# Deferred write-back of the FFN left operands, later allocation of the second residual tiles, and a reshaped load look-ahead at the start of the down projection

A Trainium2 kernel in Tile, reviewed for correctness before it was run.

## The reference

~~~python
import math
import jax, jax.numpy as jnp
from jax import lax
import numpy as np
D_MODEL = 1024
BATCH = 1
SEQ = 1024
DEPTH = 1
CHUNK = 64
HEAD_DIM = 64
N_HEADS_A = 8
N_HEADS_B = 8
WIDTH_A = N_HEADS_A * HEAD_DIM
WIDTH_B = N_HEADS_B * HEAD_DIM
LEFT_CHUNKS = 8
BAND = (LEFT_CHUNKS + 1) * CHUNK
REL_CLIP = 256
N_REL = 2 * REL_CLIP + 1
SB_BLOCK = 128
D_FF = -(-8 * D_MODEL // (3 * 256)) * 256
IN_COLS = 3 * WIDTH_A + 3 * WIDTH_B + 2 * D_MODEL
DEEPNORM_ALPHA = (2 * DEPTH) ** 0.25
DEEPNORM_BETA = (8 * DEPTH) ** -0.25
LN_EPS = 1e-5
kernel_name = "hybrid_chunk_relbias_stickbreaking_deepnorm"
def layer_norm(x, g, b):
    xf = x.astype(jnp.float32)
    mu = jnp.mean(xf, axis=-1, keepdims=True)
    var = jnp.mean(jnp.square(xf - mu), axis=-1, keepdims=True)
    y = (xf - mu) * lax.rsqrt(var + LN_EPS) * g.astype(jnp.float32) + b.astype(jnp.float32)
    return y.astype(x.dtype)
def chunk_band_attention(q, k, v, rel_bias):
    B, S, H, dh = q.shape
    nc = S // CHUNK
    qc = q.reshape(B, nc, CHUNK, H, dh)
    pad = ((0, 0), (LEFT_CHUNKS * CHUNK, 0), (0, 0), (0, 0))
    kp = jnp.pad(k, pad).reshape(B, nc + LEFT_CHUNKS, CHUNK, H, dh)
    vp = jnp.pad(v, pad).reshape(B, nc + LEFT_CHUNKS, CHUNK, H, dh)
    kb = jnp.concatenate([kp[:, j:j + nc] for j in range(LEFT_CHUNKS + 1)], axis=2)
    vb = jnp.concatenate([vp[:, j:j + nc] for j in range(LEFT_CHUNKS + 1)], axis=2)
    scores = jnp.einsum('bcqhd,bckhd->bhcqk', qc, kb).astype(jnp.float32) / math.sqrt(dh)
    i = jnp.arange(CHUNK)[:, None]
    p = jnp.arange(BAND)[None, :]
    dist = LEFT_CHUNKS * CHUNK + i - p
    idx = jnp.clip(dist, -REL_CLIP, REL_CLIP) + REL_CLIP
    bias = rel_bias.astype(jnp.float32)[:, idx]
    valid = (jnp.arange(nc)[:, None] + jnp.arange(BAND)[None, :] // CHUNK - LEFT_CHUNKS) >= 0
    scores = scores + bias[None, :, None, :, :]
    scores = jnp.where(valid[None, None, :, None, :], scores, -jnp.inf)
    probs = jax.nn.softmax(scores, axis=-1).astype(v.dtype)
    out = jnp.einsum('bhcqk,bckhd->bcqhd', probs, vb)
    return out.reshape(B, S, H * dh)
def stick_breaking_attention(q, k, v):
    B, S, H, dh = q.shape
    nb = S // SB_BLOCK
    scale = 1.0 / math.sqrt(dh)
    qb = q.reshape(B, nb, SB_BLOCK, H, dh).transpose(1, 0, 2, 3, 4)
    key_pos = jnp.arange(S)
    def one_block(args):
        q_blk, blk = args
        z = jnp.einsum('bqhd,bshd->bhqs', q_blk, k).astype(jnp.float32) * scale
        t = blk * SB_BLOCK + jnp.arange(SB_BLOCK)
        causal = (key_pos[None, :] < t[:, None])[None, None]
        log_keep = jnp.where(causal, jax.nn.log_sigmoid(-z), 0.0)
        suffix = lax.cumsum(log_keep, axis=3, reverse=True) - log_keep
        log_w = jnp.where(causal, jax.nn.log_sigmoid(z) + suffix, -jnp.inf)
        w = jnp.exp(log_w).astype(v.dtype)
        return jnp.einsum('bhqs,bshd->bqhd', w, v)
    out = lax.map(one_block, (qb, jnp.arange(nb)))
    return out.transpose(1, 0, 2, 3, 4).reshape(B, S, H * dh)
def setup_inputs(seed: int = 0) -> dict:
    key = jax.random.key(seed)
    ks = jax.random.split(key, 16)
    D = D_MODEL
    x = jax.random.normal(ks[0], (BATCH, SEQ, D), jnp.float32)
    w_in = jax.random.normal(ks[1], (DEPTH, D, IN_COLS), jnp.float32) * D ** -0.5
    col_scale = jnp.concatenate([
        jnp.ones((2 * WIDTH_A,)), jnp.full((WIDTH_A,), DEEPNORM_BETA),
        jnp.ones((2 * WIDTH_B,)), jnp.full((WIDTH_B,), DEEPNORM_BETA),
        jnp.ones((2 * D,))]).astype(jnp.float32)
    w_in = w_in * col_scale
    b_gate = 0.01 * jax.random.normal(ks[2], (DEPTH, 2 * D), jnp.float32)
    rel_bias = 0.1 * jax.random.normal(ks[3], (DEPTH, N_HEADS_A, N_REL), jnp.float32)
    w_proj_a = jax.random.normal(ks[4], (DEPTH, WIDTH_A, D), jnp.float32) * WIDTH_A ** -0.5
    w_proj_b = jax.random.normal(ks[5], (DEPTH, WIDTH_B, D), jnp.float32) * WIDTH_B ** -0.5
    w_out = jax.random.normal(ks[6], (DEPTH, D, D), jnp.float32) * (D ** -0.5 * DEEPNORM_BETA)
    ln1_g = 1.0 + 0.02 * jax.random.normal(ks[7], (DEPTH, D), jnp.float32)
    ln1_b = 0.02 * jax.random.normal(ks[8], (DEPTH, D), jnp.float32)
    w_ffn_in = jax.random.normal(ks[9], (DEPTH, D, 2 * D_FF), jnp.float32) * D ** -0.5
    w_ffn_out = jax.random.normal(ks[10], (DEPTH, D_FF, D), jnp.float32) * (D_FF ** -0.5 * DEEPNORM_BETA)
    ln2_g = 1.0 + 0.02 * jax.random.normal(ks[11], (DEPTH, D), jnp.float32)
    ln2_b = 0.02 * jax.random.normal(ks[12], (DEPTH, D), jnp.float32)
    return {"x": x, "w_in": w_in, "b_gate": b_gate, "rel_bias": rel_bias,
            "w_proj_a": w_proj_a, "w_proj_b": w_proj_b, "w_out": w_out,
            "ln1_g": ln1_g, "ln1_b": ln1_b, "w_ffn_in": w_ffn_in,
            "w_ffn_out": w_ffn_out, "ln2_g": ln2_g, "ln2_b": ln2_b}
def reference(x, w_in, b_gate, rel_bias, w_proj_a, w_proj_b, w_out,
              ln1_g, ln1_b, w_ffn_in, w_ffn_out, ln2_g, ln2_b):
    B, S, D = x.shape
    split_pts = np.cumsum([WIDTH_A, WIDTH_A, WIDTH_A, WIDTH_B, WIDTH_B, WIDTH_B, D]).tolist()
    for l in range(DEPTH):
        h = x @ w_in[l]
        qa, ka, va, qb, kb, vb, ga, gb = jnp.split(h, split_pts, axis=-1)
        heads_a = lambda t: t.reshape(B, S, N_HEADS_A, HEAD_DIM)
        heads_b = lambda t: t.reshape(B, S, N_HEADS_B, HEAD_DIM)
        y_a = chunk_band_attention(heads_a(qa), heads_a(ka), heads_a(va), rel_bias[l]) @ w_proj_a[l]
        y_b = stick_breaking_attention(heads_b(qb), heads_b(kb), heads_b(vb)) @ w_proj_b[l]
        gate_a = jax.nn.sigmoid(ga + b_gate[l, :D])
        gate_b = jax.nn.sigmoid(gb + b_gate[l, D:])
        mix = (gate_a * y_a + gate_b * y_b) @ w_out[l]
        x = layer_norm(DEEPNORM_ALPHA * x + mix, ln1_g[l], ln1_b[l])
        gu = x @ w_ffn_in[l]
        g, u = jnp.split(gu, 2, axis=-1)
        ffn = (jax.nn.silu(g) * u) @ w_ffn_out[l]
        x = layer_norm(DEEPNORM_ALPHA * x + ffn, ln2_g[l], ln2_b[l])
    return x
_drawn_inputs = setup_inputs
def setup_inputs(seed=0):
    import zlib
    import numpy as np
    out = dict(_drawn_inputs(seed))
    spreads = {}
    factors = {'b_gate': 64.0,
     'rel_bias': 8.0,
     'w_proj_a': 3.309,
     'ln1_g': 2.749,
     'ln1_b': 2.86,
     'ln2_g': 7.991,
     'ln2_b': 8.159}
    for name, (base, spread) in spreads.items():
        noise = np.random.default_rng([zlib.crc32(name.encode()), seed]).standard_normal(out[name].shape)
        drawn = base * np.exp(spread * noise) if base else spread * noise
        out[name] = __import__('jax').numpy.asarray(drawn.astype(out[name].dtype))
    for name, factor in factors.items():
        out[name] = (out[name] * factor).astype(out[name].dtype)
    return out
~~~

## The kernel before

This version passed the check below.

~~~python
from contextlib import ExitStack
import numpy as np
import concourse.bacc as _bacc
import concourse.bass as bass
import concourse.tile as tile
from concourse import bass_utils, mybir
from concourse.masks import make_identity
from concourse._compat import with_exitstack
F32 = mybir.dt.float32
F32R = mybir.dt.float32r
AF = mybir.ActivationFunctionType
ALU = mybir.AluOpType
PSUM = bass.MemoryType.PSUM
DRAM = bass.MemoryType.DRAM
P = 128
S = 1024
D = 1024
KT = D // P
DH = 64
N_PAIR = 4
N_REL = 513
D_FF = 2816
NF = D_FF // P
NP2 = NF // 2
ORDER = (5, 1, 3, 6, 2, 7, 4)
ALPHA = 2.0 ** 0.25
EPS = 1e-5
BIG = 1e30
HW = 512
LO, HI = slice(0, HW), slice(HW, 2 * HW)
LAG = 2
LEAD = (5, 6, 6, 7, 8, 8, 9, 10, 10, 11, 12, 13)
FILL = (30.0, 66.0)
SLOTS = dict(bw=9, pt=4, yt=3, qs=2, kh=2, kl=2, v=2, gt=3, kp=4, op=8, xt=16)
BANKS = dict(mm=2, sc=2, tr=3, pv=1)
@with_exitstack
def hybrid_trunk_kernel(ctx: ExitStack, tc, x, xt, w_in, b_gate, rel_bias, w_proj,
                        w_out, ln1_g, ln1_b, w_ffn_in, w_ffn_out, ln2_g, ln2_b, out):
    nc = tc.nc
    cst = ctx.enter_context(tc.tile_pool(name="cst", bufs=1))
    sml = ctx.enter_context(tc.tile_pool(name="sml", bufs=4))
    ps = ctx.enter_context(tc.tile_pool(name="ps", bufs=1, space=PSUM))
    dr = ctx.enter_context(tc.tile_pool(name="dr", bufs=1, space=DRAM))
    pool = ctx.enter_context(tc.tile_pool(name="slots", bufs=1))
    def slot(tag, name, dtype=F32):
        return pool.tile([P, 1024], dtype, tag=tag, name=name, bufs=SLOTS[tag])
    turn_of = {}
    def cycle(tags, name, dtype=F32):
        turn_of[tags] = turn_of.get(tags, -1) + 1
        return slot(tags[turn_of[tags] % len(tags)], name, dtype)
    QKV = ("qs", "kh", "kl", "v")
    def bank(tag, name):
        return ps.tile([P, HW], F32, tag=tag, name=name, bufs=BANKS[tag])
    def dram(name, n):
        return [dr.tile([P, 1024], F32, name=f"{name}{i}") for i in range(n)]
    mm = nc.tensor.matmul
    tr = nc.tensor.transpose
    dma = nc.sync.dma_start
    ident = cst.tile([P, P], F32, name="ident")
    make_identity(nc, ident)
    neghalf = cst.tile([P, 1], F32, name="neghalf")
    nc.gpsimd.memset(neghalf, -0.5)
    bg = cst.tile([P, 16], F32, name="bg")
    q_dr = [dr.tile([2 * P, S], F32, name=f"q_dr{i}") for i in range(8)]
    k_dr = [dr.tile([2 * P, S], F32, name=f"k_dr{i}") for i in range(8)]
    v_dr = dram("v_dr", 16)
    y_dr = dram("y_dr", 8)
    g_dr = dram("g_dr", 16)
    m_dr = dram("m_dr", 8)
    x1_dr = dram("x1_dr", 8)
    left_dr = {(p, i): dr.tile([P, 1024 if p == 4 else HW], F32, name=f"left_dr{p}_{i}")
               for i in range(NP2) for p in ORDER}
    rel_dr = dr.tile([8, 896], F32, name="rel_dr")
    def split(dst_h, dst_l, src):
        nc.scalar.copy(dst_h, src)
        nc.vector.tensor_tensor(dst_l, src, dst_h.bitcast(F32), ALU.subtract)
    def mm3(acc, pairs):
        n = len(pairs)
        i = 0
        for lh, ll, rh, rl in pairs:
            mm(acc, lh, rh, start=(i == 0), stop=False)
            mm(acc, lh, rl, start=False, stop=False)
            i += 1
            mm(acc, ll, rh, start=False, stop=(i == n))
    def prep_left(W, nm, src, tag="op"):
        L = W["L"] = slot("gt", f"wL{nm}")
        dma(L, src)
        W["hl"] = split_w(L, f"wl{nm}", tag)
    def split_w(raw, nm, tag):
        h = slot(tag, f"{nm}h", F32R)
        l = slot(tag, f"{nm}l", F32R)
        split(h, l, raw)
        return h, l
    def prep_right(W, nm, src, tag, tag_a=None):
        sub = ALU.subtract
        L = W["L"]
        R = W["R"] = slot("gt", f"wR{nm}")
        dma(R, src)
        ta = slot("kp", f"ta{nm}")
        tb = slot("kp", f"tb{nm}")
        nc.vector.tensor_tensor(ta[:, LO], R[:, LO], L[:, LO], sub)
        nc.vector.tensor_tensor(tb[:, LO], R[:, HI], ta[:, LO], sub)
        nc.vector.tensor_tensor(tb[:, HI], L[:, HI], tb[:, LO], sub)
        W["hb"] = split_w(tb, f"wb{nm}", tag)
        nc.vector.tensor_tensor(ta[:, HI], R[:, HI], R[:, LO], sub)
        W["ha"] = split_w(ta, f"wa{nm}", tag_a or tag)
    def prep_last(W, nm, tag):
        c = slot(tag, f"wc{nm}", F32R)
        split(c[:, LO], c[:, HI], W["R"][:, HI])
        W["c"] = c
    def product(acc, W, ops, p, first):
        if p == 3:
            wh, wl = W["c"][:, LO], W["c"][:, HI]
        else:
            key, half = {1: ("hl", LO), 2: ("hl", HI), 5: ("ha", LO), 7: ("ha", HI),
                         6: ("hb", LO), 4: ("hb", HI)}[p]
            wh, wl = W[key][0][:, half], W[key][1][:, half]
        for kt in range(4):
            ks = slice(kt * P, (kt + 1) * P)
            rh, rl = ops[p][kt]
            for i, (lw, rx) in enumerate(((wh, rh), (wh, rl), (wl, rh))):
                mm(acc, lw[:, ks], rx, start=(first and kt == i == 0),
                   stop=(kt == 3 and i == 2), skip_group_check=not first)
    def pair_steps(nm, W, ops, c, done, xtag="mm"):
        st = {}
        def begin(key, tag, p):
            st[key] = bank(tag, f"{key}{nm}")
            product(st[key], W, ops, p, True)
        def add(dst, src):
            nc.vector.tensor_tensor(dst, src, dst, ALU.add)
        def p1():
            begin("sx", xtag, 1)
            nc.scalar.copy(c("11"), st["sx"])
        def p2():
            begin("sy", "sc", 2)
            add(c("11"), st["sy"])
            done("11", None)
        def p6():
            product(st["sx"], W, ops, 6, False)
            nc.scalar.copy(c("12"), st["sx"])
        def p5():
            begin("sz", "sc", 5)
            nc.scalar.copy(c("22"), st["sz"])
        def p7():
            product(st["sx"], W, ops, 7, False)
            add(c("22"), st["sx"])
            done("22", None)
        def p3():
            product(st["sz"], W, ops, 3, False)
            add(c("12"), st["sz"])
            done("12", None)
        def p4():
            product(st["sx"], W, ops, 4, False)
            done("21", st["sx"])
        return [p1, p2, p6, p5, p7, p3, p4]
    work = []
    for br in range(2):
        for i in range(4):
            work.append(("qk", br * 4 + i, br * 12 + i, br * 12 + 4 + i))
            if i % 2:
                work.append(("v", br * 4 + i - 1, br * 12 + 8 + i - 1, br * 12 + 8 + i))
    N_GATE = 2
    work += [("g", j, 24 + j, 32 + j) for j in range(N_GATE)]
    Wa = [dict() for _ in work]
    def left(i):
        prep_left(Wa[i], f"p{i}", w_in[work[i][2]])
    def right(i):
        prep_right(Wa[i], f"p{i}", w_in[work[i][3]], "op")
        prep_last(Wa[i], f"p{i}", "kp")
    sops = {}
    s_tags = iter(["bw"] * 9 + ["pt"] * 4 + ["yt"] * 3)
    for kt in range(4):
        for nm in ("s24", "s13"):
            sops[nm, kt] = tuple(slot(next(s_tags), f"{nm}{p}{kt}", F32R) for p in "hl")
    order_k = [0, 4, 1, 5, 2, 6, 3, 7]
    xraw = [None] * KT
    for k in order_k:
        xraw[k] = cycle(QKV, f"xraw{k}")
    left(0)
    for k in order_k:
        dma(xraw[k][:, LO], xt[k * P:(k + 1) * P, LO])
    xh = [slot("xt", f"xh{k}", F32R) for k in range(KT)]
    xl = [slot("xt", f"xl{k}", F32R) for k in range(KT)]
    for k in order_k:
        split(xh[k][:, LO], xl[k][:, LO], xraw[k][:, LO])
    R0 = slot("gt", "wRp0")
    dma(R0, w_in[work[0][3]])
    Wa[0]["hr"] = split_w(R0, "wrp0", "op")
    for k in order_k[:2]:
        dma(xraw[k][:, HI], xt[k * P:(k + 1) * P, HI])
    left(1)
    for k in order_k[2:]:
        dma(xraw[k][:, HI], xt[k * P:(k + 1) * P, HI])
    for k in order_k:
        split(xh[k][:, HI], xl[k][:, HI], xraw[k][:, HI])
    for kt in range(4):
        a, b = xraw[kt], xraw[kt + 4]
        s13 = slot("kp", f"s13_{kt}")
        s24 = slot("kp", f"s24_{kt}")
        nc.vector.tensor_tensor(s13[:, LO], a[:, HI], b[:, HI], ALU.add)
        nc.vector.tensor_tensor(s24[:, LO], s13[:, LO], a[:, LO], ALU.subtract)
        nc.vector.tensor_tensor(s24[:, HI], b[:, LO], s24[:, LO], ALU.subtract)
        nc.vector.tensor_tensor(s13[:, HI], a[:, LO], a[:, HI], ALU.subtract)
        for src, nm in ((s24, "s24"), (s13, "s13")):
            split(*sops[nm, kt], src)
    def s_op(nm, half):
        return [tuple(t[:, half] for t in sops[nm, kt]) for kt in range(4)]
    ops_x = {1: [(xh[k][:, LO], xl[k][:, LO]) for k in range(4)],
             2: [(xh[k][:, LO], xl[k][:, LO]) for k in range(4, 8)],
             4: [(xh[k][:, HI], xl[k][:, HI]) for k in range(4, 8)],
             5: s_op("s13", LO), 7: s_op("s13", HI), 6: s_op("s24", LO), 3: s_op("s24", HI)}
    def small_inputs():
        rel_sb = cycle(QKV, "rel_sb")[0:8, 0:896]
        rel_in = cycle(QKV, "rel_in")[0:8, 0:N_REL]
        dma(rel_in, rel_bias)
        nc.vector.tensor_copy(rel_sb[:, 383:896], rel_in[:, ::-1])
        nc.vector.tensor_copy(rel_sb[:, 0:383], rel_in[:, 512:513].to_broadcast([8, 383]))
        dma(rel_dr, rel_sb)
        dma(bg, b_gate)
    def store_hl(d, hi, lo):
        for h in range(2):
            rows = slice(h * DH, (h + 1) * DH)
            dma(d[h * P:h * P + DH], hi[rows].bitcast(F32))
            dma(d[h * P + DH:(h + 1) * P], lo[rows])
    def project_plain(i):
        W, pair = Wa[i], work[i][1]
        accs = {}
        for half in (LO, HI):
            for side, key in enumerate(("hl", "hr")):
                tag = "pv" if side and half == HI else "tr"
                acc = accs[side, half.start] = bank(tag, f"plain{side}_{half.start}")
                wh, wl = W[key]
                mm3(acc, [(wh[:, k * P:(k + 1) * P], wl[:, k * P:(k + 1) * P],
                           xh[k][:, half], xl[k][:, half]) for k in (0, 4, 1, 5, 2, 6, 3, 7)])
        def take():
            for side, (scale, d) in enumerate(((-0.125, q_dr), (1.0, k_dr))):
                h = cycle(QKV, f"hi{side}_{i}", F32R)
                t = cycle(QKV, f"lo{side}_{i}")
                for half in (LO, HI):
                    acc = accs[side, half.start]
                    nc.scalar.activation(h[:, half], acc, AF.Copy, scale=scale)
                    nc.vector.scalar_tensor_tensor(t[:, half], acc, scale,
                                                   h[:, half].bitcast(F32),
                                                   ALU.mult, ALU.subtract)
                store_hl(d[pair], h, t)
        return take
    def project(i):
        kind, pair = work[i][:2]
        tl = {}
        def tile_of(side):
            if side not in tl:
                tl[side] = cycle(QKV, f"c{side}_{i}")
            return tl[side]
        def c(name):
            return tile_of(name[1])[:, (LO, HI)[int(name[0]) - 1]]
        def out_qk(side):
            scale = (-0.125 if pair < 4 else 0.125) if side == "1" else 1.0
            t = tl[side]
            h = cycle(QKV, f"hi{side}_{i}", F32R)
            nc.scalar.activation(h, t, AF.Copy, scale=scale)
            nc.vector.scalar_tensor_tensor(t, t, scale, h.bitcast(F32), ALU.mult, ALU.subtract)
            d = (q_dr, k_dr)[side == "2"]
            store_hl(d[pair], h, t)
        def out_v(side):
            pr = pair + int(side) - 1
            vs = [cycle(QKV, f"v{pr}_{h}", F32R).rearrange("p (t c) -> p t c", t=8)
                  for h in range(2)]
            for hf in range(2):
                tp = bank("tr", f"vtp{pr}_{hf}")
                for j in range(4):
                    o = hf * HW + j * P
                    tr(tp[:, j * P:(j + 1) * P], tl[side][:, o:o + P], ident)
                t3 = tp.rearrange("p (t c) -> p t c", t=4)
                ts_ = slice(4 * hf, 4 * hf + 4)
                for h in range(2):
                    split(vs[h][:, ts_, 0:DH], vs[h][:, ts_, DH:P],
                          t3[:, :, h * DH:(h + 1) * DH])
            for h in range(2):
                dma(v_dr[2 * pr + h].rearrange("p (t c) -> p t c", t=8), vs[h].bitcast(F32))
        def out_g(side):
            dma(g_dr[2 * pair + int(side) - 1], tl[side])
        out = dict(qk=out_qk, v=out_v, g=out_g)[kind]
        def done(name, acc):
            if name == "21":
                nc.scalar.copy(c("21"), acc)
                out("1")
            elif name == "12":
                out("2")
        return pair_steps(f"p{i}", Wa[i], ops_x, c, done)
    def run_pairs(steps, left, right, also=lambda i: None, first=2):
        n = len(steps)
        for j in range(first):
            steps[j][0]()
            steps[j][1]()
        for i in range(n):
            rest = steps[i][2:] if i < first else steps[i]
            for j, p in enumerate(rest):
                p()
                if j == 0 and i + 1 < n:
                    right(i + 1)
                if j == 1 and i + 2 < n:
                    left(i + 2)
            also(i)
    def load_w(srcs, name, raw, hl, lo_eng):
        r = raw(f"wr_{name}")
        hi = hl(f"wh_{name}", F32R)
        lo = hl(f"wl_{name}", F32R)
        srcs = srcs if isinstance(srcs, list) else [(slice(0, 1024), srcs)]
        for cs, src in srcs:
            dma(r[:, cs], src)
        nc.scalar.copy(hi, r)
        lo_eng.tensor_tensor(lo, r, hi.bitcast(F32), ALU.subtract)
        return hi, lo
    def of(tag):
        return lambda name, dtype=F32: slot(tag, name, dtype)
    def load_gate(i, lo_eng):
        return load_w(w_in[24 + (i % 2) * 8 + i // 2], f"g{i}", of("op"), of("op"), lo_eng)
    def gate(i, w):
        gt = slot("gt", f"gate{i}")
        for hf, cs in enumerate((LO, HI)):
            acc = bank("mm", f"gps{i}_{hf}")
            for k in range(KT):
                ks = slice(k * P, (k + 1) * P)
                for j, (lw, rx) in enumerate(((w[0], xh), (w[0], xl), (w[1], xh))):
                    mm(acc, lw[:, ks], rx[k][:, cs], start=(k == j == 0),
                       stop=(k == KT - 1 and j == 2))
                    yield 1.0
            nc.scalar.copy(gt[:, cs], acc)
        dma(g_dr[i], gt)
    left(2)
    take = project_plain(0)
    right(1)
    take()
    run_pairs([project(i) for i in range(1, len(work))], lambda i: left(i + 1) if i > 1 else None,
              lambda i: right(i + 1), lambda i: small_inputs() if i == 2 else None)
    first_gate = 2 * N_GATE
    first_w = load_gate(first_gate, nc.vector)
    def load_qk(hd):
        i, h = hd["i"], hd["h"]
        n = 2 * i + h
        q, k = (d[i][h * P:(h + 1) * P] for d in (q_dr, k_dr))
        for key, part in (("qs", None), ("kh", 0), ("kl", DH)):
            t = hd[key] = slot(key, f"{key}{n}", F32R)
            if part is None:
                dma(t.bitcast(F32), q)
            else:
                for half in (slice(0, DH), slice(DH, P)):
                    dma(t[half].bitcast(F32), k[part:part + DH])
        if hd["br"] == 0:
            hd["bias"] = rel_bias_tile(hd["n"])
    def load_v(hd):
        n = 2 * hd["i"] + hd["h"]
        t = slot("v", f"v{n}", F32R)
        dma(t.bitcast(F32), v_dr[n])
        hd["v"] = t.rearrange("p (t c) -> p t c", t=8)
    def scores(name, hd, b, c0, n):
        q = hd["qs"][:, b * P:(b + 1) * P]
        ksl = slice(b * P + c0, b * P + c0 + n)
        sc = bank("sc", name)
        mm(sc[:, 0:n], q, hd["kh"][:, ksl], start=True, stop=False)
        mm(sc[:, 0:n], q, hd["kl"][:, ksl], start=False, stop=True)
        return sc
    def weight_tiles(nm, g):
        if g == 0:
            return [slot("bw", f"w_{nm}_{i}") for i in range(4)]
        t = [slot("bw", f"w_{nm}_{i}") for i in range(2)]
        return [t[0][:, 0:512], t[0][:, 512:896], t[1][:, 0:256], t[1][:, 256:384]]
    def rel_bias_tile(head):
        braw = slot("kp", f"braw{head}")
        src = rel_dr[head:head + 1, 0:640]
        dma(braw[:, 0:640],
            bass.AP(tensor=src.tensor, offset=src.offset, ap=[[1, P], [1, 640]]))
        bias = slot("kp", f"bias{head}")
        nc.scalar.activation(bias[:, 0:640], braw[:, 0:640][:, ::-1], AF.Copy, scale=-1.0)
        nc.gpsimd.memset(bias[0:DH, 576:640], BIG)
        nc.gpsimd.memset(bias[DH:P, 0:DH], BIG)
        return bias
    def soft_block(hd, b, s):
        nm = f"a{hd['n']}_{b}"
        bias = hd["bias"]
        w = min(5, 8 - b) * P
        st = sml.tile([P, 4], F32, name=f"st_{nm}", tag="st", bufs=8)
        cuts = [(0, 320), (320, 320)] if w == 640 else [(0, w)]
        for i, (c0, n) in enumerate(cuts):
            sc = scores(f"sc_{nm}_{i}", hd, b, c0, n)
            nc.vector.tensor_tensor_reduce(
                out=s[:, c0:c0 + n], in0=sc[:, 0:n], in1=bias[:, c0:c0 + n],
                op0=ALU.add, op1=ALU.min, scale=1.0,
                scalar=(3.0e38 if i == 0 else st[:, 0:1]), accum_out=st[:, i:i + 1])
        m = len(cuts) - 1
        nc.scalar.activation(s[:, 0:w], s[:, 0:w], AF.Exp, bias=st[:, m:m + 1],
                             scale=-1.0, accum_out=st[:, 2:3])
        nc.vector.reciprocal(st[:, 3:4], st[:, 2:3])
        nc.gpsimd.tensor_scalar(s[:, 0:w], s[:, 0:w], st[:, 3:4], 0.0, ALU.mult, ALU.add)
    aside = []
    def ident_ps():
        if not aside:
            aside.append(bank("tr", "ident_ps"))
            nc.vector.memset(aside[0], 0.0)
            nc.vector.tensor_copy(aside[0][:, 0:P], ident)
        return aside[0]
    def stick_block(hd, b, be):
        nm = f"b{hd['n']}_{b}"
        w = (8 - b) * P
        kp = slot("kp", f"kp_{nm}")
        nc.gpsimd.memset(be[:, 0:1], 0.0)
        c1 = max((4 - b) * P, 320)
        cuts = [(0, c1), (c1, w - c1)] if b < 4 else [(0, w)]
        for c0, n in cuts:
            sc = scores(f"sc_{nm}_{c0}", hd, b, c0, n)
            e = c0 + n
            m0 = max(c0, 1)
            nc.scalar.activation(kp[:, c0:e], sc[:, 0:n], AF.Sigmoid, scale=-1.0)
            nc.scalar.activation(be[:, m0:e], sc[:, m0 - c0:n], AF.Sigmoid)
            if c0 == 0:
                nc.vector.tensor_tensor_scan(kp[:, 0:P], kp[:, 0:P], ident_ps()[:, 0:P], 0.0,
                                             ALU.mult, ALU.add)
            s0 = max(c0, P)
            if s0 < e:
                nc.vector.tensor_tensor_scan(kp[:, s0:e], kp[:, s0:e], ident_ps()[:, 0:e - s0],
                                             kp[:, s0 - 1:s0], ALU.mult, ALU.bypass)
            nc.gpsimd.tensor_tensor(be[:, m0:e], be[:, m0:e], kp[:, m0 - 1:e - 1], ALU.mult)
    def value_steps(hd, g, wt):
        br, h = hd["br"], hd["h"]
        reach = (4, 8)[br]
        q0 = 4 * g
        nm = f"{'ab'[br]}{hd['n']}_{g}"
        pv = []
        kbs = [4, 5, 6, 7, 3, 2, 1, 0] if g == 0 else [7, 6, 5, 4]
        steps = []
        for i, kb in enumerate(kbs):
            lo_q = max(q0, kb - reach)
            hi_q = min(q0 + 3, kb)
            n = (hi_q - lo_q + 1) * P
            pts = []
            def turn(kb=kb, lo_q=lo_q, hi_q=hi_q, n=n, pts=pts):
                tp = bank("tr", f"tp_{nm}_{kb}")
                for qb in range(lo_q, hi_q + 1):
                    tr(tp[:, (qb - lo_q) * P:(qb - lo_q + 1) * P],
                       wt[qb - q0][:, (kb - qb) * P:(kb - qb + 1) * P], ident)
                pt = slot("pt", f"pt_{nm}_{kb}", F32R)
                split(pt[:, 0:n], pt[:, HW:HW + n], tp[:, 0:n])
                pts.append(pt)
            def mult(i=i, kb=kb, lo_q=lo_q, n=n, pts=pts):
                v = hd["v"]
                if i == 0:
                    pv.append(bank("pv", f"pv_{nm}"))
                last = i == len(kbs) - 1
                cs = slice((lo_q - q0) * P, (lo_q - q0) * P + n)
                pt = pts[0]
                mm(pv[0][:, cs], v[:, kb, :], pt[:, 0:n], start=(i == 0), stop=False)
                mm(pv[0][:, cs], v[:, kb, :], pt[:, HW:HW + n], start=False, stop=last)
                if last:
                    yt = hd["yt"]()
                    r = slice(h * DH, (h + 1) * DH)
                    gs = slice(g * HW, (g + 1) * HW)
                    both, cs = (yt, gs) if h == 0 else (slot("yt", f"yv_{nm}"), LO)
                    nc.scalar.copy(both[:, cs], pv[0])
                    nc.vector.tensor_tensor(yt[r, gs], both[0:DH, cs], both[DH:P, cs], ALU.add)
                    if h == 1 and g == 1 and hd["i"] < 7:
                        dma(y_dr[hd["i"]], yt)
            steps.append((turn, mult, i == 0))
        return steps
    def fill_all():
        w = first_w
        for i in range(first_gate, 16):
            nxt = load_gate(i + 1, nc.gpsimd) if i < 15 else load_proj(0, 0, "op", nc.gpsimd)
            yield from gate(i, w)
            w = nxt
        for i in range(4):
            reload_y(i, nc.gpsimd)
        for cc in range(4):
            nxt = load_proj(0, cc + 1, "op", nc.gpsimd) if cc < 3 else None
            if cc < 3:
                reload_y(4 + cc, nc.gpsimd)
            for j in range(2):
                c = 2 * cc + j
                t = slot("gt", f"gA{c}")
                reload_gate(t, c, 0)
                for hf, cs in enumerate((LO, HI)):
                    acc = bank("mm", f"yAps{c}_{hf}")
                    for k in range(4):
                        ks = slice(j * HW + k * P, j * HW + (k + 1) * P)
                        for n, (lw, rx) in enumerate(((w[0], yh), (w[0], yl), (w[1], yh))):
                            mm(acc, lw[:, ks], rx[k][:, cs], start=(k == n == 0),
                               stop=(k == 3 and n == 2))
                            yield 1.0
                    nc.vector.tensor_tensor(t[:, cs], acc, t[:, cs], ALU.mult)
                if c < KEEP:
                    dma(m_dr[c], t)
                else:
                    kept[c] = t
            w = nxt
    def load_proj(br, cc, raw, eng):
        return load_w([(cs, w_proj[2 * cc + j][:, br * HW:(br + 1) * HW])
                       for j, cs in enumerate((LO, HI))], f"y{br}_{cc}", of(raw), of("op"), eng)
    KEEP, kept = 5, {}
    yh, yl = [None] * 8, [None] * 8
    def reload_y(i, eng):
        raw = slot("op", f"yraw{i}")
        dma(raw, y_dr[i])
        yh[i] = slot("xt", f"yh{i}", F32R)
        yl[i] = slot("xt", f"yl{i}", F32R)
        nc.scalar.copy(yh[i], raw)
        eng.tensor_tensor(yl[i], raw, yh[i].bitcast(F32), ALU.subtract)
    def reload_gate(t, c, br):
        dma(t, g_dr[2 * c + br])
        col = br * 8 + c
        nc.scalar.activation(t, t, AF.Sigmoid, bias=bg[:, col:col + 1])
    fill = fill_all()
    state = dict(t=0.0, done=False)
    def fill_until(t):
        while state["t"] < t and not state["done"]:
            try:
                state["t"] += next(fill)
            except StopIteration:
                state["done"] = True
    heads = []
    last_yt = []
    for i in range(8):
        ytile = []
        def yt_of(i=i, ytile=ytile):
            if not ytile:
                ytile.append(slot("yt", f"yt{i}"))
                last_yt[:] = ytile
            return ytile[0]
        for h in range(2):
            heads.append(dict(br=i // 4, h=h, n=(i % 4) * 2 + h, yt=yt_of, i=i))
    wunits, vsteps = [], []
    for hd in heads:
        for g in range(2):
            box = []
            for j in range(4):
                def unit(hd=hd, g=g, j=j, box=box):
                    if j == 0:
                        box.extend(weight_tiles(f"{'ab'[hd['br']]}{hd['n']}_{g}", g))
                    (soft_block, stick_block)[hd["br"]](hd, 4 * g + j, box[j])
                wunits.append(unit)
            for st in range(8 - 4 * g):
                vsteps.append((hd, g, st, box))
    wi = 0
    pend = []
    steps_of = {}
    nhead = 12
    goal = 0.0
    load_qk(heads[0])
    load_v(heads[0])
    for si, (hd, g, st, box) in enumerate(vsteps):
        hidx, pos = si // nhead, si % nhead
        if hidx < 15 and pos == 1:
            load_qk(heads[hidx + 1])
        if hidx < 15 and pos == 4:
            load_v(heads[hidx + 1])
        while wi < min(hidx * 8 + LEAD[pos], len(wunits)):
            wunits[wi]()
            wi += 1
        if st == 0:
            steps_of[(hidx, g)] = value_steps(hd, g, box)
        turn, mult, begins = steps_of[(hidx, g)][st]
        turn()
        last = goal
        goal += FILL[hd["br"]] / nhead
        fill_until(0.5 * (last + goal))
        pend.append((mult, begins))
        if len(pend) > LAG:
            m_, begins = pend.pop(0)
            if begins:
                fill_until(goal)
            m_()
        fill_until(goal)
    for m_, _ in pend:
        m_()
    yh[7], yl[7] = slot("xt", "yh7", F32R), slot("xt", "yl7", F32R)
    split(yh[7], yl[7], last_yt[0])
    fill_until(1e9)
    mh, ml = [], []
    for c in range(8):
        m_slot = of("bw") if c < 4 else lambda name, dtype: cycle(QKV, name, dtype)
        mh.append(m_slot(f"mh{c}", F32R))
        ml.append(m_slot(f"ml{c}", F32R))
    acc_t = [slot(tag, f"acc{tt}") for tt, tag in enumerate(["pt"] * 4 + ["yt"] * 3 + ["bw"])]
    for n, c in enumerate((6, 7, 5, 4, 0, 1, 2, 3)):
        if n % 2 == 0:
            w = load_proj(1, c // 2, "op", nc.vector)
        gB = slot("kp", f"gB{c}")
        reload_gate(gB, c, 1)
        if c in kept:
            mA = kept[c]
        else:
            mA = slot("op", f"mA{c}")
            dma(mA, m_dr[c])
        for hf, cs in enumerate((LO, HI)):
            acc = bank("sc", f"yBps{c}_{hf}")
            mm3(acc, [(w[0][:, ks], w[1][:, ks], yh[4 + k][:, cs], yl[4 + k][:, cs])
                      for k, ks in ((k, slice((c % 2) * HW + k * P, (c % 2) * HW + (k + 1) * P))
                                    for k in range(4))])
            nc.vector.tensor_tensor(gB[:, cs], acc, gB[:, cs], ALU.mult)
            nc.vector.tensor_tensor(mA[:, cs], gB[:, cs], mA[:, cs], ALU.add)
            split(mh[c][:, cs], ml[c][:, cs], mA[:, cs])
    def bcast(src, t):
        dma(t, bass.AP(tensor=src.tensor, offset=src.offset, ap=[[0, P], [1, D]]))
        return t
    def layer_norm(t, g, b, name, quick, done=lambda cs: None):
        st = sml.tile([P, 12], F32, name=f"bn_{name}", tag="bn")
        mv = sml.tile([P, 3], F32, name=f"mv_{name}", tag="mv")
        for hf in range(2):
            nc.vector.bn_stats(st[:, 6 * hf:6 * hf + 6], t[:, hf * HW:(hf + 1) * HW])
        nc.vector.bn_aggr(mv[:, 0:2], st)
        nc.vector.tensor_scalar(mv[:, 2:3], mv[:, 1:2], EPS, None, ALU.add)
        nc.gpsimd.tensor_tensor(mv[:, 2:3], mv[:, 2:3], neghalf, ALU.pow)
        nc.vector.scalar_tensor_tensor(t, t, mv[:, 0:1], g, ALU.subtract, ALU.mult)
        if quick:
            for cs in (LO, HI):
                nc.vector.scalar_tensor_tensor(t[:, cs], t[:, cs], mv[:, 2:3], b[:, cs],
                                               ALU.mult, ALU.add)
                done(cs)
        else:
            nc.scalar.activation(t, t, AF.Copy, scale=mv[:, 2:3])
            nc.gpsimd.tensor_tensor(t, t, b, ALU.add)
            done(slice(0, D))
    ops_1 = {p: [] for p in range(1, 8)}
    x1raw = []
    def x1_operands(hf, acc_t):
        for kt in range(4):
            tps = []
            for k in (kt, kt + 4):
                tp = bank("tr", f"x1ps{hf}_{k}")
                for j in range(4):
                    tr(tp[:, j * P:(j + 1) * P], acc_t[4 * hf + j][:, k * P:(k + 1) * P], ident)
                tps.append(tp)
            if hf == 0:
                raw = slot("op", f"x1raw{kt}")
                for i in range(2):
                    o = slot("xt", f"x1A1{i}_{kt}", F32R)
                    split(o[:, LO], o[:, HI], tps[i])
                    nc.scalar.copy(raw[:, (LO, HI)[i]], tps[i])
                    ops_1[1 + i].append((o[:, LO], o[:, HI]))
                x1raw.append(raw)
            else:
                raw = x1raw[kt]
                s13 = slot("kp", f"x1s13_{kt}")
                s24 = slot("kp", f"x1s24_{kt}")
                nc.scalar.copy(s13[:, LO], tps[1])
                nc.vector.tensor_tensor(s13[:, HI], raw[:, LO], tps[0], ALU.subtract)
                nc.vector.tensor_tensor(s13[:, LO], tps[0], s13[:, LO], ALU.add)
                o = slot("bw", f"x1A22_{kt}", F32R)
                split(o[:, LO], o[:, HI], tps[1])
                ops_1[4].append((o[:, LO], o[:, HI]))
                nc.vector.tensor_tensor(s24[:, LO], s13[:, LO], raw[:, LO], ALU.subtract)
                nc.vector.tensor_tensor(s24[:, HI], raw[:, HI], s24[:, LO], ALU.subtract)
                for src, pa, pb, tags in ((s24, 6, 3, ("xt",)), (s13, 5, 7, QKV)):
                    h = cycle(tags, f"x1S{pa}{pb}h_{kt}", F32R)
                    l = cycle(tags, f"x1S{pa}{pb}l_{kt}", F32R)
                    split(h, l, src)
                    ops_1[pa].append((h[:, LO], l[:, LO]))
                    ops_1[pb].append((h[:, HI], l[:, HI]))
    for tt in range(8):
        dma(acc_t[tt], x[tt * P:(tt + 1) * P, :])
    g1 = bcast(ln1_g, slot("kp", "ln1g"))
    b1 = bcast(ln1_b, slot("kp", "ln1b"))
    Wf = [dict() for _ in range(NF)]
    def left_f(f):
        prep_left(Wf[f], f"f{f}", w_ffn_in[f], "pt" if f == 2 else "op")
    def right_f(f):
        prep_right(Wf[f], f"f{f}", w_ffn_in[NF + f], ("bw", "pt")[f % 2],
                   "op" if f == 1 else None)
        if f:
            prep_last(Wf[f], f"f{f}", "op")
    h_of = {}
    def left_sums(i, t):
        ha, hb = h_of.pop(2 * i), h_of.pop(2 * i + 1)
        sa, sb = slot("op", f"sa{i}"), slot("op", f"sb{i}")
        tt = nc.gpsimd.tensor_tensor
        hi = t[:, LO].bitcast(F32R)
        nc.scalar.copy(hi, hb[:, HI])
        tt(sa[:, LO], ha[:, HI], hb[:, HI], ALU.add)
        tt(sb[:, LO], ha[:, LO], ha[:, HI], ALU.subtract)
        tt(sa[:, HI], sa[:, LO], ha[:, LO], ALU.subtract)
        tt(sb[:, HI], hb[:, LO], sa[:, HI], ALU.subtract)
        tt(hb[:, HI].bitcast(F32R), hb[:, HI], t[:, LO], ALU.subtract)
        for p, src in ((1, ha[:, LO]), (2, hb[:, LO]), (5, sa[:, LO]), (6, sa[:, HI]),
                       (7, sb[:, LO]), (3, sb[:, HI])):
            dma(left_dr[p, i], src)
        for cs, src in ((LO, t[:, LO]), (HI, hb[:, HI])):
            dma(left_dr[4, i][:, cs], src)
    def up_steps(f):
        tl = {}
        def c(name):
            if name == "12":
                if "h" not in tl:
                    tl["h"] = slot("bw" if f % 2 == 0 and f > 2 else "yt", f"h{f}")
                    h_of[f] = tl["h"]
                return tl["h"][:, LO]
            if "t" not in tl:
                tl["t"] = slot("bw" if f == 2 else "yt", f"gt{f}")
            return tl["t"][:, LO if name == "11" else HI]
        def done(name, acc):
            if name == "11":
                nc.scalar.activation(c("11"), c("11"), AF.Silu)
            elif name == "12":
                nc.vector.tensor_tensor(c("12"), c("12"), c("11"), ALU.mult)
            elif name == "21":
                h = tl["h"]
                nc.scalar.activation(h[:, HI], acc, AF.Silu)
                nc.vector.tensor_tensor(h[:, HI], h[:, HI], c("22"), ALU.mult)
                if f % 2:
                    left_sums(f // 2, tl["t"])
        return pair_steps(f"f{f}", Wf[f], ops_1, c, done, "pv" if f == 2 else "mm")
    for half_k in range(2):
        wo = [load_w(w_out[(4 * half_k + j) * P:(4 * half_k + j + 1) * P, :], f"o{half_k}_{j}",
                     of("gt"), of("xt"), nc.vector) for j in range(4)]
        if half_k == 1:
            left_f(0)
            right_f(0)
            left_f(1)
        for tt in range(8):
            ts_ = slice(tt * P, (tt + 1) * P)
            for hf, cs in enumerate((LO, HI)):
                acc = bank("mm" if hf == 0 else "sc", f"ops{half_k}_{tt}_{hf}")
                mm3(acc, [(mh[4 * half_k + j][:, ts_], ml[4 * half_k + j][:, ts_],
                           wo[j][0][:, cs], wo[j][1][:, cs]) for j in range(4)])
                nc.vector.scalar_tensor_tensor(
                    acc_t[tt][:, cs], acc_t[tt][:, cs], ALPHA if half_k == 0 else 1.0, acc,
                    ALU.mult, ALU.add)
            if half_k == 1:
                layer_norm(acc_t[tt], g1, b1, f"1_{tt}", tt % 4 >= 2)
                dma(x1_dr[tt], acc_t[tt])
                if tt % 4 == 3:
                    x1_operands(tt // 4, acc_t)
                if tt == 3:
                    left_f(2)
    prep_last(Wf[0], "f0", "op")
    run_pairs([up_steps(f) for f in range(NF)], lambda f: left_f(f) if f > 2 else None, right_f,
              first=3)
    acc_t = [slot("op", f"x1_{tt}") for tt in range(8)]
    rows = [[None] * NP2, [None] * NP2]
    row_tags = iter([("xt",)] * 16 + [("bw",)] * 6)
    steps = [(p, i) for p in ORDER for i in range(NP2)]
    base = {p: n * NP2 for n, p in enumerate(ORDER)}
    raw_l, t1, ops = {}, {}, {}
    def load_rows(side, i):
        rows[side][i] = cycle(next(row_tags), f"rows{side}_{i}")
        dma(rows[side][i], w_ffn_out[(2 * i + side) * P:(2 * i + side + 1) * P, :])
    def load(s):
        p, i = steps[s]
        if p in (5, 3):
            load_rows((5, 3).index(p), i)
        if i % 2 == 0:
            raw_l["t"] = slot("gt", f"raw{p}_{i}")
        raw_l[p, i] = raw_l["t"][:, (LO, HI)[i % 2]]
        dma(raw_l[p, i], left_dr[p, i])
    def right_sums(s):
        p, i = steps[s]
        tt = nc.vector.tensor_tensor
        a, b = rows[0][i], rows[1][i]
        if p == 5:
            t1[i] = slot("kp", f"t1_{i}")[:, LO]
            tt(t1[i], a[:, HI], a[:, LO], ALU.subtract)
        elif p == 3:
            tt(a[:, HI], b[:, HI], a[:, HI], ALU.subtract)
            tt(a[:, LO], a[:, HI], a[:, LO], ALU.add)
    def last_sum(i):
        a, b = rows[0][i], rows[1][i]
        nc.vector.tensor_tensor(b[:, LO], b[:, LO], a[:, LO], ALU.subtract)
    wide = iter(["pt"] * 4 + ["bw"] * 3 + ["kp"] * 4)
    def split_to(tags, name, src):
        t = cycle(tags, name, F32R)
        split(t[:, LO], t[:, HI], src)
        return t
    def split_left(s):
        p, i = steps[s]
        ops["l", s] = split_to(QKV, f"dl{p}_{i}", raw_l.pop((p, i)))
    def load_last(i):
        t = ops["l", base[4] + i] = slot(next(wide), f"dl4_{i}", F32R)
        dma(t.bitcast(F32), left_dr[4, i])
    def split_right(s):
        p, i = steps[s]
        if p == 5:
            src = t1.pop(i)
        else:
            src = rows[p in (3, 2, 4)][i][:, HI if p in (3, 7) else LO]
        ops["r", s] = split_to(("xt",) if p == 4 else QKV, f"dr{p}_{i}", src)
    def triple(acc, s, mt, last):
        l, r = ops["l", s], ops["r", s]
        fresh = steps[s][0] in (5, 1, 2)
        lh, ll = (l[:, o + mt * P:o + (mt + 1) * P] for o in (0, HW))
        for n, (lw, rx) in enumerate(((lh, r[:, LO]), (lh, r[:, HI]), (ll, r[:, LO]))):
            mm(acc, lw, rx, start=(fresh and steps[s][1] == n == 0), stop=(last and n == 2),
               skip_group_check=not fresh)
    def take(tt, half, bank_, first):
        dst = acc_t[tt][:, half]
        if first:
            nc.vector.scalar_tensor_tensor(dst, dst, ALPHA, bank_, ALU.mult, ALU.add)
        else:
            nc.vector.tensor_tensor(dst, bank_, dst, ALU.add)
    takes = {5: (4, HI, True), 1: (0, LO, True), 3: (0, HI, True), 6: (0, HI, False),
             2: (0, LO, False), 7: (4, HI, False)}
    def end_row(tt):
        layer_norm(acc_t[tt], *norm2, f"2_{tt}", True,
                   lambda cs: dma(out[tt * P:(tt + 1) * P, cs], acc_t[tt][:, cs]))
    LOADS, SPLITS = 9, 3
    queue = {"load": 0, "sums": 0, "l": 0, "r": 0}
    def advance(kind, upto, f):
        while queue[kind] <= min(upto, len(steps) - 1):
            f(queue[kind])
            queue[kind] += 1
    def feed(s):
        for d in range(SPLITS + 1):
            advance("load", min(s + LOADS, base[4] - 1), load)
            advance("sums", s + d + 1, right_sums)
            advance("l", min(s + d, base[4] - 1), split_left)
            advance("r", min(s + d, base[4] - 1), split_right)
    def set_of(k):
        return [bank(t, f"dn{k}_{mt}") for mt, t in enumerate(
            ("tr", "tr", "tr", "pv") if k % 2 else ("mm", "mm", "sc", "sc"))]
    sets = {}
    left = []
    for s, (p, i) in enumerate(steps[:base[4]]):
        feed(s)
        if p == 5 and i == 4:
            for tt in (4, 5, 6, 7, 0, 1, 2, 3):
                dma(acc_t[tt], x1_dr[tt])
        if i == 0 and p in (5, 1, 2):
            sets[p] = set_of({5: 1, 1: 2, 2: 3}[p])
            if p != 2:
                sets[{5: 3, 1: 6}[p]] = sets[p]
            if p == 1:
                sets[7] = sets[4] = sets[1]
        if left and i >= 1:
            take(*left.pop(0))
        if p == 6:
            load_last(i)
        if p == 2:
            last_sum(i)
        if p == 7:
            split_right(base[4] + i)
            if i == 0:
                norm2 = [bcast(src, slot("yt", f"ln2{n}"))
                         for src, n in ((ln2_g, "g"), (ln2_b, "b"))]
            if i in (6, 9):
                end_row((6, 9).index(i))
        for mt in range(4):
            triple(sets[p][mt], s, mt, i == NP2 - 1)
        if i == NP2 - 1:
            t0, half, first = takes[p]
            left = [(t0 + mt, half, sets[p][mt], first) for mt in range(4)]
    while left:
        take(*left.pop(0))
    for mt in range(4):
        for i in range(NP2):
            triple(sets[4][mt], base[4] + i, mt, i == NP2 - 1)
        if mt < 2:
            end_row(2 + mt)
        take(4 + mt, LO, sets[4][mt], True)
        end_row(4 + mt)
def granules(w):
    k, n = w.shape[0] // P, w.shape[1] // P
    return np.ascontiguousarray(w.reshape(k, P, n, P).transpose(2, 1, 0, 3).reshape(n, P, k * P))
def layout(inputs):
    arr = {n: np.asarray(a)[0] for n, a in inputs.items()}
    x = arr["x"][::-1]
    arrs = dict(
        x=x, xt=x.T, w_in=granules(arr["w_in"]), b_gate=arr["b_gate"].reshape(16, P).T,
        rel_bias=arr["rel_bias"],
        w_proj=granules(np.concatenate([arr["w_proj_a"], arr["w_proj_b"]])),
        w_out=arr["w_out"], ln1_g=arr["ln1_g"], ln1_b=arr["ln1_b"],
        w_ffn_in=granules(arr["w_ffn_in"]), w_ffn_out=arr["w_ffn_out"],
        ln2_g=arr["ln2_g"], ln2_b=arr["ln2_b"])
    return {n: np.ascontiguousarray(a) for n, a in arrs.items()}
def kernel(**inputs):
    arrs = layout(inputs)
    nc = _bacc.Bacc("TRN2", target_bir_lowering=False, num_devices=1,
                     dynamic_dma_scratch_size=1024)
    ap = {n: nc.dram_tensor(f"in_{n}_dram", a.shape, mybir.dt.from_np(a.dtype),
                            kind="ExternalInput").ap() for n, a in arrs.items()}
    o = nc.dram_tensor("out_0_dram", (1, S, D), F32, kind="ExternalOutput").ap()
    with tile.TileContext(nc) as tc:
        hybrid_trunk_kernel(tc, **ap, out=o[0])
    r = bass_utils.run_bass_kernel_spmd(
        nc, [{f"in_{n}_dram": a for n, a in arrs.items()}], core_ids=[0])
    return np.ascontiguousarray(r.results[0]["out_0_dram"][:, ::-1, :])
~~~

## The change

The FFN up phase writes seven left operands per row pair to DRAM, and the down phase reads them back. The change queues those stores and issues them behind the next weight prefetch, so that weight loads are not held up on the sync queue. The stores still queued at the end of the up phase are issued inside the first steps of the down projection, with the operands needed first at the front and the first load window shaped around them. The residual tiles `x1_*` are now allocated and loaded one per step, so their `op` slots can still hold the last sums meanwhile.

~~~diff
--- before.py
+++ after.py
@@ -677,13 +677,21 @@
         tt(sb[:, LO], ha[:, LO], ha[:, HI], ALU.subtract)
         tt(sa[:, HI], sa[:, LO], ha[:, LO], ALU.subtract)
         tt(sb[:, HI], hb[:, LO], sa[:, HI], ALU.subtract)
         tt(hb[:, HI].bitcast(F32R), hb[:, HI], t[:, LO], ALU.subtract)
-        for p, src in ((1, ha[:, LO]), (2, hb[:, LO]), (5, sa[:, LO]), (6, sa[:, HI]),
+        for p, src in ((5, sa[:, LO]), (1, ha[:, LO]), (2, hb[:, LO]), (6, sa[:, HI]),
                        (7, sb[:, LO]), (3, sb[:, HI])):
-            dma(left_dr[p, i], src)
+            stores.append((left_dr[p, i], src))
         for cs, src in ((LO, t[:, LO]), (HI, hb[:, HI])):
-            dma(left_dr[4, i][:, cs], src)
+            stores.append((left_dr[4, i][:, cs], src))
+    stores = []
+    def store_left(n=99):
+        for _ in range(min(n, len(stores))):
+            dma(*stores.pop(0))
+    def ahead_f(f):
+        if 2 < f < NF:
+            left_f(f)
+        store_left()
     def up_steps(f):
         tl = {}
         def c(name):
             if name == "12":
@@ -729,11 +737,10 @@
                     x1_operands(tt // 4, acc_t)
                 if tt == 3:
                     left_f(2)
     prep_last(Wf[0], "f0", "op")
-    run_pairs([up_steps(f) for f in range(NF)], lambda f: left_f(f) if f > 2 else None, right_f,
-              first=3)
-    acc_t = [slot("op", f"x1_{tt}") for tt in range(8)]
+    run_pairs([up_steps(f) for f in range(NF)], ahead_f, right_f, first=3)
+    acc_t = [None] * 8
     rows = [[None] * NP2, [None] * NP2]
     row_tags = iter([("xt",)] * 16 + [("bw",)] * 6)
     steps = [(p, i) for p in ORDER for i in range(NP2)]
     base = {p: n * NP2 for n, p in enumerate(ORDER)}
@@ -805,9 +812,9 @@
             f(queue[kind])
             queue[kind] += 1
     def feed(s):
         for d in range(SPLITS + 1):
-            advance("load", min(s + LOADS, base[4] - 1), load)
+            advance("load", min(s + (LOADS if s > 2 else 9 - s), base[4] - 1), load)
             advance("sums", s + d + 1, right_sums)
             advance("l", min(s + d, base[4] - 1), split_left)
             advance("r", min(s + d, base[4] - 1), split_right)
     def set_of(k):
@@ -815,12 +822,15 @@
             ("tr", "tr", "tr", "pv") if k % 2 else ("mm", "mm", "sc", "sc"))]
     sets = {}
     left = []
     for s, (p, i) in enumerate(steps[:base[4]]):
+        if s in (3, 6):
+            store_left({3: 1, 6: 99}[s])
         feed(s)
-        if p == 5 and i == 4:
-            for tt in (4, 5, 6, 7, 0, 1, 2, 3):
-                dma(acc_t[tt], x1_dr[tt])
+        if p == 5 and i >= 3:
+            tt = (i + 1) % 8
+            acc_t[tt] = slot("op", f"x1_{tt}")
+            dma(acc_t[tt], x1_dr[tt])
         if i == 0 and p in (5, 1, 2):
             sets[p] = set_of({5: 1, 1: 2, 2: 3}[p])
             if p != 2:
                 sets[{5: 3, 1: 6}[p]] = sets[p]
~~~

## The check

The check is the build for the chip, then a run in the instruction-level simulator with its race detector on. The run must end, and the outputs must be finite and agree with the reference within bounds. The ways it can end:

A. it passes
B. a data race: two accesses to the same memory (SBUF, PSUM or DRAM) that nothing orders, a PSUM bank conflict among them
C. a semaphore race: a wait that different increments can meet, or an increment or clear that is not ordered with a wait and can change what the wait sees
D. deadlock or hang: instructions wait on each other for ever, whether the build finds the cycle, the simulator stops, or the run times out
E. NaN or inf turns up in an output or on the way
F. wrong values: finite, but they differ from the reference by more than the check allows
G. a read of memory that was never written or still holds another tile's data, or an access out of bounds
H. the build refuses the kernel: no space, an operand or instruction that the hardware rules do not allow, or a check of the builder such as low-precision accumulation
I. the chip stops the program with an error

## The review, before the run

The riskiest place is the hand-over of `left_dr` between the phases. Every store now goes through `stores`, and only `store_left()` drains it. It is called from `ahead_f`, and in the down loop by `store_left({3: 1, 6: 99}[s])`.

**Drain points in the up phase.** `run_pairs` is unchanged and calls `left` only under `if j == 1 and i + 2 < n`, with n = 22. The last call is therefore at i = 19, as `ahead_f(21)`. `left_sums(k)` runs in the last step of f = 2k+1, and its eight stores go out at i = 2k+2.
- k = 0..8: the drain falls at i = 2..18, where the callback exists. These are safe.
- k = 9: queued at the end of f = 19. Its drain would be at i = 20, but 22 < 22 is false, so nothing is issued.
- k = 10: queued at the end of f = 21, with no callback left.

Sixteen stores are pending when the down loop starts, and `left_dr[5, 9]` is first. The guard `if 2 < f < NF` in `ahead_f` suggests that a call with f = 22 was expected. `run_pairs` never makes it.

**Loads against these stores.** At s = 0 the window is `9 - s` = 9. `advance` is inclusive, so `load(0)` to `load(9)` are traced at once. `steps[9]` is (5, 9), so `dma(raw_l[p, i], left_dr[p, i])` reads `left_dr[5, 9]` three steps before `store_left(1)` at s = 3.

The single store at s = 3 is then spent on (5, 9). The same `feed(3)` extends loads to 3 + 9 = 12, which includes step 10, (5, 10). That store goes out only at s = 6. Two DRAM tiles are thus read before any write to them in program order.

Tile derives order from the traced sequence. It sees no earlier writer for these loads and would order the store after the load (write after read). Semaphores cannot repair this. The numbers fit a design with only k = 10 pending: store (5, 10) at s = 3, then load step 10.

The fault should first show as a read of never-written memory. If the read is let through, NaN reaches `split_left` and the p = 5 products. A build deadlock is possible if the load waits for a slot given only at the store.

**Other pending operands.** The remaining stores go out at s = 6. The earliest load among them is (1, 9), step 20, traced at s = 11. Safe.

**Slots held by queued stores.**
- `yt` has 3 slots. After `left_sums(0)`, `h0`, `h1` and `gt1` fill them, and `h2` is first written before the stores are traced. The stores depend only on finished sums, so they can be scheduled first. There is no cycle.
- `op` has 8 slots. `sa9`, `sb9`, `sa10` and `sb10` hold four until s = 6. `x1_4`, `x1_5` and `x1_6` take three at s = 3..5. Seven of eight, so it fits.
- `gt` has 3 slots. The ten loads need five tiles, and splits 0..3, traced in the same `feed(0)`, release the first two. The s = 0 window also reached 9 before the change.

**Sources of the queued stores.** `ha`, `hb`, `sa`, `sb` and `t` are not written after `left_sums`, and each tile lives to its last reader. Safe.

**Residual tiles.** `tt = (i + 1) % 8` for i = 3..10 gives 4, 5, 6, 7, 0, 1, 2, 3, each once. The first `take` comes at step (1, 1), after all eight loads. Safe.

**PSUM, shapes, dtypes, numerics.** Banks, accumulation groups and arithmetic are untouched. Store slices match their DRAM tiles: 512 columns each, with two halves for p = 4.

Least trust: the first `feed(0)` reading `left_dr[5, 9]` while its store still sits in `stores`.

Chances: A 3%, B 2%, C 1%, D 8%, E 15%, F 2%, G 64%, H 4%, I 1%.

Forecast: G.

## The result

The version produced NaN or inf.

~~~text
NonfiniteError: left_dr5_9_212 has 65536 nan elements, 100%
~~~

## The repair

A later version passed the same check. Against the failing version:

~~~diff
--- before.py
+++ after.py
@@ -687,10 +687,6 @@
     def store_left(n=99):
         for _ in range(min(n, len(stores))):
             dma(*stores.pop(0))
-    def ahead_f(f):
-        if 2 < f < NF:
-            left_f(f)
-        store_left()
     def up_steps(f):
         tl = {}
         def c(name):
@@ -738,7 +734,8 @@
                 if tt == 3:
                     left_f(2)
     prep_last(Wf[0], "f0", "op")
-    run_pairs([up_steps(f) for f in range(NF)], ahead_f, right_f, first=3)
+    run_pairs([up_steps(f) for f in range(NF)], lambda f: left_f(f) if f > 2 else None, right_f,
+              lambda f: store_left() if f % 2 == 0 else None, first=3)
     acc_t = [None] * 8
     rows = [[None] * NP2, [None] * NP2]
     row_tags = iter([("xt",)] * 16 + [("bw",)] * 6)
~~~

## Which parts matter

Each of these was run through the same check:

- only the part of the repair at lines 741 to 741 (from `run_pairs([up_steps(f) for f in range(NF)], ahead_f, right_f, first=3)`) of the failing version: passed the check

## Why

The load of `left_dr[5, 9]` is traced before any store to that tile. The store still sits in the Python list `stores` at that point.

**How the store is left behind.** In the failing version `left_sums` issues no store itself; it appends its eight stores to `stores`. During the up phase the list is emptied only by `ahead_f`, which `run_pairs` calls as its `left` argument under `if j == 1 and i + 2 < n`.
- With n = `NF` = 22, the last call comes at i = 19 and is `ahead_f(21)`.
- `left_sums(k)` runs in the last step of f = 2k+1, so its eight stores are drained at i = 2k+2.
- For k = 0..8 that is i = 2..18, where the callback exists.
- For k = 9 it would be i = 20, but 20 + 2 < 22 is false.
- For k = 10 no trip remains.

Sixteen stores therefore enter the down projection, with `left_dr[5, 9]` at their head.

**How the load comes first.** The down loop calls `feed(0)` at s = 0. Its load bound is `s + 9 - s` = 9 and `advance` is inclusive, so steps 0 to 9 are loaded. `ORDER` begins with 5 and `NP2` is 11, so step 9 is (5, 9), and `dma(raw_l[p, i], left_dr[p, i])` reads its tile.

The first drain in this loop is `store_left({3: 1, 6: 99}[s])` at s = 3. Tile derives order from the traced sequence. It had no earlier writer to wait for and could only place the store after the load.

`left_dr` has a separate DRAM tile for every (p, i), and nothing else writes it. The simulator's NaN fill was therefore still in place. The message fits exactly: `left_dr5_9_212 has 65536 nan elements, 100%`, and 128 × 512 is 65536, the whole tile.

By the same count a second tile is loaded before its store. The one store at s = 3 goes to (5, 9), and `feed(3)` then loads steps 10 to 12. The store of (5, 10) comes only at s = 6. The message names (5, 9) alone and does not show this.

**The repair.** Line 741 passes the old `left` lambda again and gives `run_pairs` an `also` callback, `lambda f: store_left() if f % 2 == 0 else None`. `also(i)` runs at the end of every trip, with no look-ahead condition.
- The stores of k = 9 now go out at the end of i = 20.
- Only the eight stores of k = 10 remain, and `left_dr[5, 10]` is their head.
- At s = 0, 1 and 2 the load bound stays at 9, and step 9 already has its writer.
- At s = 3 `store_left(1)` issues (5, 10) before `feed(3)` loads step 10.
- The rest go out at s = 6. The earliest of their loads is (1, 10), step 21, traced at s = 12.

This cures the fault: each store is traced before its load, so Tile can order the pair. It does not merely silence the check.

The run with line 741 alone passed, so it is sufficient for this check. Deleting `ahead_f` only removes a function that is no longer called.

**Not settled.** The message does not name the instruction at which the check fired. Draining all pending stores before `feed(0)` would also put each writer first, but that variant is not run.

## On a chip

Yes, judging by the code: the DMA would load whatever bytes `left_dr[5, 9]` and `left_dr[5, 10]` held in DRAM, and product 5 would use them. Its banks are taken into the `HI` half of row tiles 4 to 7 and, through `sets[3]`, of row tiles 0 to 3, and the layer norm then spreads the error over whole rows. No run on a chip is shown, and the bytes an unwritten DRAM tile holds there are not shown either, so the result could be finite wrong values or NaN.

## The review in hindsight

The review found the cause but chose the wrong letter: G at 64% against E at 15%. The deciding step was right: it evaluated `if j == 1 and i + 2 < n` at i = 20, counted sixteen pending stores, and set `load(9)` at s = 0 against `store_left(1)` at s = 3. It named `left_dr[5, 9]`, the tile in the message.

The step that went wrong was "The fault should first show as a read of never-written memory." It assumed that the simulator refuses such a read, and made NaN the case "If the read is let through". Here the read of `left_dr[5, 9]` ended in the NaN error instead. Memory never written is filled with NaN.

The allocation showed that the fill was still in place: `left_dr` makes one DRAM tile per `(p, i)` under its own name, with no earlier occupant. The load could therefore only meet the NaN fill, which points to E.

Its slot counts for `yt` and `op` raised no false alarm. The repaired version drains still later in the even trips and passes.

## What to carry to other kernels

When stores are moved into a queue that a loop callback drains, list the trips on which the callback really fires, and count what remains queued after the last one. A look-ahead callback guarded by `i + 2 < n` is silent for the last two trips. Then compare each remaining store with the first traced load of the same tile: Tile orders accesses as they are traced, so a load traced first gets no wait on its data. Where the tile is a DRAM tile read as float32, as here, and has never been written, the simulator shows this as a tile full of NaN.
